# A change to a kernel

A Trainium2 kernel in raw Bass. Each change is traced through the code before it is run; then its result is given, and at the end why.

## The inputs

From the reference program:

~~~python
D_MODEL = 2048
BATCH = 1
SEQ = 256
DEPTH = 1
D_RNN = 2048
RNN_BLOCKS = 16
RNN_BLOCK_W = D_RNN // RNN_BLOCKS
CONV_W = 4
LRU_C = 8.0
HEAD_DIM = 128
HEADS_PER_GROUP = 8
DILATED_GROUPS = ((128, 1), (512, 4), (2048, 16))
N_GROUPS = len(DILATED_GROUPS)
N_ATTN_HEADS = N_GROUPS * HEADS_PER_GROUP
D_QKV = N_ATTN_HEADS * HEAD_DIM
D_ATTN_OUT = HEADS_PER_GROUP * HEAD_DIM
ATTN_BLOCK = 128
ROPE_THETA = 500000.0
ROT_DIM = HEAD_DIM // 4
NORM_EPS = 1e-6
SPLIT_SIZES = (D_RNN, D_RNN, D_QKV, D_QKV, D_QKV, D_ATTN_OUT, D_MODEL, D_MODEL)
D_IN_TOTAL = 2 * D_RNN + 3 * D_QKV + D_ATTN_OUT + 2 * D_MODEL
DEPTH_2 = 2
CTX_LEN = 256
GRID_W = 64
D_MIX = D_MODEL
ATT_WIDTH = D_MIX // 2
POOL_WIDTH = D_MIX // 4
CONV_WIDTH = D_MIX - ATT_WIDTH - POOL_WIDTH
ATT_HEADS = 8
ATT_HD = ATT_WIDTH // (2 * ATT_HEADS)
ATT_VD = 2 * ATT_HD
POOL_WINDOWS = (2, 4, 8, 16)
POOL_GROUPS = len(POOL_WINDOWS)
POOL_GD = POOL_WIDTH // POOL_GROUPS
CONV_K = 31
Q_BLOCK = 128
EPS = 1e-6
def setup_inputs(seed=0):
    out = dict(first_inputs(seed))
    for name, value in second_inputs(seed + 1).items():
        if name != "x":
            out[name + "_2"] = value
    return out
def setup_inputs(seed=0):
    import zlib
    import numpy as np
    out = dict(_drawn_inputs(seed))
    spreads = {}
    factors = {'b_rg': 8.0,
     'b_ig': 8.0,
     'ln_post_g': 3.881,
     'b_mod_2': 4.352,
     'norm_g_2': 5.092,
     'lambda_q1_2': 6.335,
     'lambda_k1_2': 6.06,
     'lambda_q2_2': 7.448,
     'lambda_k2_2': 64.0,
     'subln_g_2': 23.649,
     'pool_scale_2': 8.0,
     'b_dw_2': 34.087,
     'conv_ln_g_2': 32.185,
     'conv_ln_b_2': 64.0}
    for name, (base, spread) in spreads.items():
        noise = np.random.default_rng([zlib.crc32(name.encode()), seed]).standard_normal(out[name].shape)
        drawn = base * np.exp(spread * noise) if base else spread * noise
        out[name] = jnp.asarray(drawn.astype(out[name].dtype))
    for name, factor in factors.items():
        out[name] = (out[name] * factor).astype(out[name].dtype)
    return out
~~~

## The kernel

This version passes the check below. Parts that the changes do not touch are left out, as marked.

~~~python
from collections import namedtuple
from contextlib import ExitStack
import math
import concourse.bass as bass
from concourse import mybir
F32 = mybir.dt.float32
F32R = mybir.dt.float32r
ALU = mybir.AluOpType
ACT = mybir.ActivationFunctionType
AX = mybir.AxisListType
ds = bass.ds
P = 128
T = 256
NT = T // P
D = 2048
KT = D // P
CH = 512
EPS = 1e-6
D_RNN = 2048
HG = 8
# ... lines 21 to 35 left out
NCH = D // CH
# ... lines 37 to 41 left out
HP = H2 // 2
# ... lines 43 to 50 left out
SCALE2 = float(D // 2 // (2 * H2)) ** -0.5
STRAIGHT = 4
# ... lines 53 to 136 left out
        first = AT[h][2 * x.values * t]
# ... lines 138 to 155 left out
class Chain:
    def __init__(self, sem):
        self.sem, self.base, self.n = sem, 0, 0
    def link(self, ins):
        ins.then_inc(self.sem, 1)
        self.n += 1
        return self.base + self.n
    def wait(self, eng, value=None):
        eng.wait_ge(self.sem, self.base + self.n if value is None else value)
    def enter(self, step, per):
        self.first = self.base + self.n
# ... lines 167 to 171 left out
def build_program(nc, t, out):
    with ExitStack() as ctx:
        KB = 1024
        base = nc.sbuf_base + (-nc.sbuf_base) % 64
        def at(name, off, shape, dt=F32):
            return nc.alloc_sbuf_tensor_at(name, shape, dt, offset=base + off)
# ... lines 178 to 199 left out
        o_hi = at("o_hi", regO, [P, HG, T], F32R)
        o_lo = at("o_lo", regO + 8 * KB, [P, HG, T], F32R)
# ... lines 202 to 252 left out
        sm = at("sm", cm + 4096, [P, 64])
# ... lines 254 to 276 left out
        vc = at("vc", regO + 8 * KB, [P, NT, H2 * P])
        H = KB // 2
# ... lines 279 to 288 left out
        qkT2 = at("qkT2", rt + 57 * H, [P, 2, CH])
        prb = at("prb", rt + 65 * H, [P, 4, CH])
        prb_r = turned_view("prb", rt + 65 * H, [P, 4, CH])
        aT = at("aT", rt + 81 * H, [P, 8, P])
        o2s = at("o2s", rt + 89 * H, [P, 2, NT, P])
        rtmp2 = at("rtmp2", rt + 93 * H, [P, NT, CH])
        kcs = at("kcs", rt + 101 * H, [P, 2, T])
# ... lines 296 to 334 left out
        X = [ctx.enter_context(nc.psum_tensor(f"aux{a}", [P, CH], F32)) for a in range(4)]
        LNPRE, CONVW, CONVB, BRG, BIG = 0, 16, 80, 96, 112
# ... lines 337 to 345 left out
        roped, qkT_ps, qkT_sb, scores_ps, masked, negmax, probs = (
            sem(n) for n in ("roped", "qkT_ps", "qkT_sb", "scores_ps", "masked", "negmax", "probs"))
        pT_ps, pT_sb, pv_ps, og_ready, oT_ps, oT_hi, oT_lo = (
# ... lines 349 to 361 left out
            def at(self, name, value):
                use = self.use - (name == "roped")
                return self.sems[name], self.totals[name] * use + value
# ... lines 365 to 376 left out
        WHOLE = dict(
# ... lines 378 to 381 left out
            aT_ps=H2, aT_sb=2 * H2, pv_ps=H2, o_sb=H2, sq=2 * H2, ms=HP, sd=HP, og=4 * HP, oT_ps=HP, o_hi=HP, o_lo=HP,
# ... lines 383 to 509 left out
        def _(sp):
# ... lines 511 to 513 left out
            def tokens(m):
# ... lines 515 to 658 left out
                def link(ins):
                    nonlocal n
                    ins.then_inc(S["win"], 1)
                    n += 1
                    pool.wait_ge(*S.at("win", n))
# ... lines 664 to 685 left out
                        pool.tensor_copy(kcs[:, :, :], kc[:, 2 * p:2 * p + 2, :]).then_inc(S["keys_r"], 4)
# ... lines 687 to 749 left out
        def _(pe):
            def turn(dst, src):
                return pe.transpose(dst.bitcast(F32R), src, ident[:, :])
# ... lines 753 to 771 left out
            def scores(p, g):
                for h in range(2):
                    pe.wait_ge(qkT_sb, 6 * p + 2 * g + h + 1)
                    x = X[h]
                    pe.matmul(x[:, 0:P], qkT[:, h, 0:P], qkT[:, h, 2 * P:3 * P], start=True, stop=True)
                    pe.matmul(x[:, P:3 * P], qkT[:, h, P:2 * P], qkT[:, h, 2 * P:4 * P],
                              start=True, stop=True).then_inc(scores_ps, 1)
# ... lines 779 to 789 left out
            def pv(p, h):
                pe.wait_ge(pT_sb, 2 * p + h + 1)
                if h == 0:
                    pe.wait_ge(masked, 6 * p + 6)
                else:
                    pe.wait_ge(og_ready, 2 * p + 1)
                hs = slice(h * P, (h + 1) * P)
                o = X[2][:, P:2 * P]
                for g in range(NG):
                    pe.matmul(o, pT[:, 3 * g], vt[:, g, 0, hs], start=g == 0, stop=g == NG - 1)
                o = X[2][:, 2 * P:3 * P]
                for g in range(NG):
                    pe.matmul(o, pT[:, 3 * g + 1], vt[:, g, 0, hs], start=g == 0, stop=False)
                    last = pe.matmul(o, pT[:, 3 * g + 2], vt[:, g, 1, hs], start=False, stop=g == NG - 1)
                last.then_inc(pv_ps, 1)
            def t_o(p):
                pe.wait_ge(og_ready, 2 * p + 2)
                pe.wait_ge(pT_sb, 2 * p + 2)
                for h in range(2):
                    for m in range(NT):
                        last = turn(X[2][:, (2 * h + m) * P:(2 * h + m + 1) * P], og_r[:, m, h, :])
                last.then_inc(oT_ps, 1)
# ... lines 812 to 973 left out
            def context_keys(s):
                S = ST[s]
                q = QA(s)
                for c in range(4):
                    if c >= 2:
                        pe.wait_ge(*S.at("ev_act", c - 1))
                        pe.wait_ge(*S.at("ev_dve", c - 1))
                    else:
                        pair_free(s, c)
                    for g in range(8):
# ... lines 984 to 987 left out
                        if c in (1, 2) and g == 4:
                            pe.wait_ge(*S.at("ev_act", c))
                            pe.wait_ge(*S.at("ev_dve", c))
# ... lines 991 to 993 left out
            def stream(s):
# ... lines 995 to 999 left out
                def t_qk(p, first):
                    if rotary:
                        pe.wait_ge(*S.at("roped", 8 * (p + 1)))
                    else:
                        pe.wait_ge(*S.at("ev_dve", STRAIGHT + 2 * p + 1))
                        pe.wait_ge(*S.at("ev_act", STRAIGHT + 2 * p + 1))
                    for h in range(2):
# ... lines 1007 to 1014 stand in the diff
                        last.then_inc(S["qkT_ps"], 1)
                def scores(p, h):
                    if h == 0:
                        pe.wait_ge(*S.at("qkT_sb", 4 * p + 4))
                        pe.wait_ge(*S.at("keys_r", 4 * p + 4))
                        pe.wait_ge(*S.at("o_sb", 2 * p))
                    else:
                        pe.wait_ge(*S.at("aT_sb", 4 * p + 2))
                        pe.wait_ge(*S.at("o_hi", p))
                        pe.wait_ge(*S.at("o_lo", p))
# ... lines 1025 to 1040 stand in the diff
                        pe.wait_ge(*S.at("o_sb", 2 * p))
                    for m in range(NT):
                        for k in range(nk):
                            last = turn(X[m + h][:, k * P:(k + 1) * P], prb_r[:, m, k * P:(k + 1) * P])
                    last.then_inc(S["aT_ps"], 1)
                def pv(p, h):
                    pe.wait_ge(*S.at("aT_sb", 4 * p + 2 * h + 2))
                    if h == 0:
                        pe.wait_ge(*S.at("prob", 8 * p + 8))
                    else:
                        pe.wait_ge(*S.at("o_sb", 2 * p + 1))
                    pe.wait_ge(*S.at("ev_act", STRAIGHT + 2 * p + 2))
                    pe.wait_ge(*S.at("ev_dve", STRAIGHT + 2 * p + 2))
                    for m in range(NT):
                        for k in range(nk):
                            own = s != 0 and k < 2
                            v = vg[:, k, h * P:(h + 1) * P] if own else vc[:, k % 2, ds(256 * p + P * h, P)]
                            last = pe.matmul(X[3][:, (2 * h + m) * P:(2 * h + m + 1) * P], aT[:, 4 * m + k], v,
                                             start=k == 0, stop=k == nk - 1)
                    last.then_inc(S["pv_ps"], 1)
                def t_o(p):
                    pe.wait_ge(*S.at("og", 4 * p + 4))
                    for h in range(2):
                        for m in range(NT):
                            last = turn(X[2][:, (2 * h + m) * P:(2 * h + m + 1) * P], og2_r[:, h, m])
                    last.then_inc(S["oT_ps"], 1)
                q = QA(s)
                for n in range(32):
                    mod_visit(q + n)
                    if n == 20:
                        pe.wait_ge(*S.at("ev_dve", 2))
                        eight(0, stg_r, 0).then_inc(S["uT_ps"], 1)
                    if n == 28:
                        pe.wait_ge(*S.at("ev_dve", 3))
                        pe.wait_ge(*S.at("ev_act", 3))
# ... lines 1076 to 1078 left out
                    if g == 0 and c >= 2:
                        pe.wait_ge(*S.at("ev_act", c - 1))
                        pe.wait_ge(*S.at("ev_dve", c - 1))
                    elif g == 0:
                        pair_free(s, c)
                    products(pe, q, n, (c + flip) % 2, 2 * g, a_hi, a_lo, g == 0, g == 7)
                def iteration(p, level):
                    q = QP(s, p)
                    for n in range(SGP):
                        mod_visit(q + n)
                        if level == 0:
                            if n == 8:
                                pe.wait_ge(*S.at("ev_dve", 4))
                                pe.wait_ge(*S.at("up_r", 2))
                                eight(0, stg2_r, 0).then_inc(S["gpT_ps"], 1)
                                pe.wait_ge(*S.at("win", 12))
                                pe.wait_ge(*S.at("pool_in", 32))
                                pe.wait_ge(*S.at("up_r", 2))
                                if s:
                                    pe.wait_ge(mod_chunk, len(SUMS) - (s == 1))
                                for g in range(4):
# ... lines 1100 to 1106 stand in the diff
                                pe.wait_ge(*S.at("prob", 8 * (p - 1) + 4))
                                t_o(p - 2)
                            if n == 7:
                                scores(p - 1, 1)
                            if n == 12:
                                t_probs(p - 1, 1)
# ... lines 1113 to 1122 stand in the diff
                            pe.wait_ge(*S.at("ev_dve", STRAIGHT + 2 * p + (c - 1)))
                        products(pe, q, n, (c + flip) % 2, 2 * g, a_hi, a_lo, g == 0, g == 7)
                iteration(0, 0)
                iteration(1, 1)
                for p in range(2, HP):
                    iteration(p, 2)
                q, p = QT(s), HP - 1
# ... lines 1130 to 1136 stand in the diff
                        pe.wait_ge(*S.at("ev_act", EV))
                        pe.wait_ge(*S.at("ev_dve", EV))
                        for m in range(NT):
# ... lines 1140 to 1161 stand in the diff
                            tokens = slice(m * P, (m + 1) * P)
                            for k in range(4):
                                pe.matmul(X[m][:, :], c_hi[:, k, tokens], wpw_hi[region][:, k], start=k == 0, stop=False)
                                pe.matmul(X[m][:, :], c_lo[:, k, tokens], wpw_hi[region][:, k], start=False, stop=False)
                                last = pe.matmul(X[m][:, :], c_hi[:, k, tokens], wpw_lo[region][:, k], start=False, stop=k == 3)
                        last.then_inc(S["pw_ps"], 1)
                        t_o(p)
# ... lines 1169 to 1176 left out
                    if n < 8:
                        if n == 0:
                            pe.wait_ge(*S.at("ev_act", EV - 1))
                            pe.wait_ge(*S.at("ev_dve", EV - 1))
                        products(pe, q, n, flip, 2 * n, a_hi, a_lo, n == 0, n == 7)
                        continue
                    c, j = OUT_ORDER[n - 8]
                    if j == 0:
# ... lines 1185 to 1187 left out
                        elif c == 1:
                            pe.wait_ge(*S.at("ev_act", EV + 1))
                            pe.wait_ge(*S.at("ev_dve", EV + 1))
                        else:
                            pe.wait_ge(*S.at("res", 2 * NT * (c - 2) + NT))
                    if j in (2, 3):
                        pe.wait_ge(*S.at("o_hi", j + 1))
# ... lines 1195 to 1210 left out
        def _(act):
# ... lines 1212 to 1255 left out
            def softmax_exp(p):
                for h in range(2):
# ... lines 1258 to 1260 left out
                    act.activation(v0, v0, ACT.Exp, bias=small[:, 8 + 2 * h:9 + 2 * h],
                                   accum_out=small[:, 12 + 2 * h:13 + 2 * h]).then_inc(probs, 1)
                    act.activation(v1, v1, ACT.Exp, bias=small[:, 9 + 2 * h:10 + 2 * h],
                                   accum_out=small[:, 13 + 2 * h:14 + 2 * h]).then_inc(probs, 1)
# ... lines 1265 to 1279 left out
            def gate_sigmoids(p, rest):
                act.wait_ge(gates_ps, 2 * p + 1 + rest)
                for kind, j in [(1, 2), (1, 3)] if rest else [(0, 0), (0, 1), (0, 2), (0, 3), (1, 0), (1, 1)]:
                    bank = X[j // 2] if kind == 0 else X[2 - j // 2 * 2]
                    act.activation((ra, ib)[kind][:, j], bank[:, (j % 2) * T:(j % 2 + 1) * T], ACT.Sigmoid,
                                   bias=cols_a[:, ds((BRG, BIG)[kind] + 4 * p + j, 1)]).then_inc(gates_sb, 1)
# ... lines 1286 to 1412 left out
            def context_keys(s):
                S = ST[s]
                q = QA(s)
                for n in range(32):
# ... lines 1417 to 1426 left out
                    if n in (15, 23):
# ... lines 1428 to 1431 left out
                        for j in range(2):
                            act.activation(kc[:, 4 * c + 2 * j:4 * c + 2 * j + 2, :], pair_of(X[j], 0), ACT.Copy).then_inc(S["kT_sb"], 1)
                    if n == 27:
                        act.wait_ge(split_used, STR_SG[s] + 24)
                        act.wait_ge(mod_rows, rows_after(11, 4))
                        act.activation(vc[:, 1, 0:CH], acc[0][1][:, :], ACT.Copy).then_inc(S["ev_act"], 1)
            def stream(s):
# ... lines 1439 to 1444 left out
                def qkT_copy(p):
                    for h in range(2):
                        act.wait_ge(*S.at("qkT_ps", 2 * p + h + 1))
                        act.wait_ge(*S.at("sc_ps", 2 * p))
                        if s == 1 and p == 0 and h == 0:
                            act.wait_ge(mod_rows, OPS_BEFORE[11])
                        if s:
                            act.activation(kq_hi[h][:, 0:2 * T], X[h][:, :], ACT.Copy).then_inc(S["qkT_sb"], 1)
                            continue
                        if p == 0 and h == 0:
                            act.wait_ge(mod_rows, rows_after(9, 2))
                        act.activation(qkT2[:, h, 0:T], X[h][:, 0:T], ACT.Copy).then_inc(S["qkT_sb"], 1)
                        dst = kc[:, ds(2 * p + h, 1), :].rearrange("p a c -> p (a c)")
                        act.activation(dst, X[h][:, T:2 * T], ACT.Copy).then_inc(S["qkT_sb"], 1)
                    if s:
                        act.wait_ge(*(ST[0].at("qkT_sb", 2 * H2) if s == 1 else ST[2].at("kT_sb", 4)))
                        for h in range(2):
                            act.activation(kq_hi[h][:, 2 * T:], kc[:, 2 * p + h, :], ACT.Copy).then_inc(S["qkT_sb"], 1)
                def exps(p, h):
                    act.wait_ge(*S.at("nmax", 2 * p + h + 1))
                    act.wait_ge(*S.at("aT_ps", 2 * p + h))
# ... lines 1466 to 1471 stand in the diff
                    for m in range(NT):
                        act.activation(aT[:, 4 * m:4 * m + nk], X[m + h][:, 0:nk * P].rearrange("p (b c) -> p b c", b=nk),
                                       ACT.Copy).then_inc(S["aT_sb"], 1)
                def squares(p):
                    act.wait_ge(*S.at("o_sb", 2 * p + 2))
                    for h in range(2):
                        for m in range(NT):
                            act.activation(og2[:, h, m], o2s[:, h, m], ACT.Square,
                                           accum_out=sm[:, 24 + 2 * h + m:25 + 2 * h + m]).then_inc(S["sq"], 1)
                def roots(p):
                    act.wait_ge(*S.at("ms", p + 1))
                    act.activation(sm[:, 32:36], sm[:, 28:32], ACT.Sqrt).then_inc(S["sd"], 1)
                def o_high(p):
# ... lines 1485 to 1487 left out
                    act.activation(b_hi[:, ds(2 * p, 2), :], pair_of(X[2], 0), ACT.Copy).then_inc(S["o_hi"], 1)
                def vg_read(p, last):
                    act.wait_ge(split_used, HEAD_SG[s] + 16 + SGP * p)
                    act.wait_ge(*S.at("og", 4 * p))
                    act.wait_ge(*S.at("pv_ps", 2 * p))
                    for m in range(NT):
                        act.activation(vg[:, m, 256:512], pair[1][m][:, 256:512], ACT.Sigmoid).then_inc(S["vsig"], 1)
                    dst = vc[:, 1, ds(256 * p, 256)] if s == 0 else vg[:, 1, 0:256]
                    act.activation(dst, pair[1][1][:, 0:256], ACT.Copy).then_inc(S["ev_act"], 1)
                q = QA(s)
                for n in range(32):
                    hi(act, q, n)
                    if s == 0 and n == 3:
                        act.wait_ge(split_used, STR_SG[0])
                        act.activation(y_tc[:, 1, CH * (NCH - 1):], acc[1][1][:, :], ACT.Copy).then_inc(y_act, 1)
# ... lines 1503 to 1522 left out
                    if n == 18:
# ... lines 1524 to 1527 left out
                        act.activation(stg2[:, 1], pair[1][1][:, :], ACT.Sigmoid).then_inc(S["ev_act"], 1)
                    if n == 24:
                        act.wait_ge(*S.at("uT_ps", 1))
                        for j in range(2):
                            act.activation(upad[:, 2 * j:2 * j + 2, PADW:PADW + T], pair_of(X[j], 0), ACT.Copy).then_inc(S["upad_r"], 1)
                    if n == 26:
                        done(3)
                        act.activation(stg[:, 1], pair[0][1][:, :], ACT.Copy).then_inc(S["ev_act"], 1)
                    if n == 31:
                        act.wait_ge(*S.at("upT_ps", 1))
                        for j in range(2):
                            act.activation(upl[:, 2 * j:2 * j + 2, PADW:PADW + T], pair_of(X[j], 0), ACT.Copy).then_inc(S["up_r"], 1)
                def iteration(p, level):
                    q = QP(s, p)
                    for n in range(SGP):
                        hi(act, q, n)
                        if level == 0:
                            if n == 2:
                                done(4)
                                act.activation(stg2[:, 0], pair[1][0][:, :], ACT.Sigmoid)
                                act.activation(stg2[:, 1], pair[1][1][:, :], ACT.Sigmoid).then_inc(S["ev_act"], 1)
                            if n == 10:
                                act.wait_ge(*S.at("gpT_ps", 1))
                                for j in range(2):
                                    act.activation(gp[:, 2 * j:2 * j + 2, :], pair_of(X[j], 0), ACT.Copy).then_inc(S["gp_r"], 1)
                            if n == 13:
                                act.wait_ge(*S.at("yp", 4))
                                act.activation(b_hi[:, 8:12, :], win_a[:, :, 0:T], ACT.Copy).then_inc(S["yp_hi"], 1)
                        if level >= 1:
                            if level >= 2 and n == 1:
                                roots(p - 2)
# ... lines 1559 to 1572 stand in the diff
                            act.wait_ge(*S.at("qkT_ps", 2 * p))
                            act.activation(qk2[:, 1], pair[0][1][:, :], ACT.Copy).then_inc(S["ev_act"], 1)
                        if n == 15:
                            qkT_copy(p)
                            if level >= 1:
                                squares(p - 1)
# ... lines 1579 to 1581 left out
                    iteration(p, 2)
                q, p = QT(s), HP - 1
                for n in range(TAIL):
                    hi(act, q, n)
                    if n == 0:
                        roots(p - 1)
# ... lines 1588 to 1602 stand in the diff
                            act.activation(cT[:, 2 * j:2 * j + 2, :], pair_of(pair[1][j], 0), ACT.Copy).then_inc(S["cT_sb"], 1)
                        act.wait_ge(*S.at("cT_sb", 2))
                        for j in range(4):
                            g, b = LNG + 4 * l + j, LNB + 4 * l + j
                            i = act.activation(lnsig[:, j], cT[:, j], ACT.Sigmoid, scale=cols_b[:, g:g + 1], bias=cols_b[:, b:b + 1])
                        i.then_inc(S["conv_act"], 1)
                    if n == 10:
                        act.wait_ge(split_used, TAIL_SG[s] + 8)
                        act.activation(stg[:, 0], pair[0][0][:, :], ACT.Sigmoid)
                        act.activation(stg[:, 1], pair[0][1][:, :], ACT.Sigmoid).then_inc(S["ev_act"], 1)
                    if n == 11:
                        aT_copy(p, 1)
                    if n == 12:
                        act.wait_ge(*S.at("ln_y", 1))
                        act.activation(c_hi[:, :, :], cT[:, :, :], ACT.Copy).then_inc(S["conv_act"], 1)
                        act.wait_ge(*S.at("pw_in", 64))
                        for j in range(2):
                            act.activation(wpw_hi[region][:, 2 * j:2 * j + 2, :], wpw[region][:, 2 * j:2 * j + 2, :],
                                           ACT.Copy).then_inc(S["conv_act"], 1)
# ... lines 1622 to 1627 left out
                    if n == 19:
# ... lines 1629 to 1631 left out
                        elif s == 1:
                            act.wait_ge(gate_out, 16 * 10)
                        for j in range(2):
                            act.activation(b_hi[:, 12 + 2 * j:14 + 2 * j, :], pair_of(X[j], 0), ACT.Copy).then_inc(S["yc_hi"], 1)
# ... lines 1636 to 1641 left out
            def final_squares(c):
                act.wait_ge(*ST[3].at("res", 2 * NT * (c + 1)))
                cs = slice(CH * c, CH * (c + 1))
                for m in range(NT):
                    i = 24 + NT * c + m
                    act.activation(squares_out[1][:, m, cs], xo[:, m, cs], ACT.Square,
                                   accum_out=small[:, i:i + 1]).then_inc(ss_ready, 1)
# ... lines 1649 to 1668 left out
        def _(dve):
# ... lines 1670 to 1765 left out
            def row_max(p):
                dve.wait_ge(masked, 6 * p + 6)
                for h in range(2):
                    step.link(dve.tensor_reduce(small[:, 8 + 2 * h:9 + 2 * h], s_sb[:, h, :, 0:P], AX.XY, ALU.max, negate=True))
                    dve.tensor_reduce(small[:, 9 + 2 * h:10 + 2 * h], s_sb[:, h, :, P:3 * P], AX.XY, ALU.max,
                                      negate=True).then_inc(negmax, 1)
# ... lines 1772 to 2076 left out
                        dve.tensor_copy(stg[:, 0], acc[c % 2][0][:, :]).then_inc(S["ev_dve"], 1)
                    if n == 27:
                        dve.wait_ge(split_used, STR_SG[s] + 24)
                        dve.tensor_copy(vc[:, 0, 0:CH], acc[0][0][:, :]).then_inc(S["ev_dve"], 1)
            def stream(s, last_stage_end):
# ... lines 2082 to 2087 left out
                def rope(p):
                    dve.wait_ge(tables_in, 16 * 9)
                    dve.wait_ge(*S.at("ev_act", STRAIGHT + 2 * p + 1))
                    dve.wait_ge(*S.at("ev_dve", STRAIGHT + 2 * p + 1))
# ... lines 2092 to 2094 left out
                    step.wait(dve)
                    step.link(dve.tensor_tensor(v, v, cos, ALU.mult))
                    step.wait(dve)
                    half = lambda x, i: x[:, :, :].rearrange("p m (b c) -> p (m b) c", c=32)[:, :, 16 * i:16 * i + 16]
                    dve.tensor_tensor(half(qk2, 0), half(qk2, 0), half(rtmp2, 1), ALU.subtract).then_inc(S["roped"], 4)
                    dve.tensor_tensor(half(qk2, 1), half(qk2, 1), half(rtmp2, 0), ALU.add).then_inc(S["roped"], 4)
                def qk_low(p):
                    if p == 0:
                        dve.wait_ge(*S.at("gpT_ps", 1))
                    for h in range(2):
                        dve.wait_ge(*S.at("qkT_sb", 4 * p + h + 1))
                        dve.wait_ge(*S.at("sc_ps", 2 * p))
                        dve.tensor_tensor(kq_lo[h][:, 0:2 * T], X[h][:, :], kq_hi[h][:, 0:2 * T].bitcast(F32),
                                          ALU.subtract).then_inc(S["keys_r"], 1)
                def maxima(p, h):
                    dve.wait_ge(*S.at("sc_ps", 2 * p + h + 1))
                    for b in range(4):
                        step.link(dve.tensor_reduce(sm[:, 8 + b:9 + b], X[b][:, 0:nk * P], AX.X, ALU.max, negate=True))
                    step.wait(dve)
                    dve.tensor_scalar(sm[:, 12:16], sm[:, 8:12], SCALE2, None, ALU.mult).then_inc(S["nmax"], 1)
                def mix(p, h):
                    dve.wait_ge(*S.at("prob", 8 * p + 4 * h + 4))
                    step.link(dve.reciprocal(sm[:, 22:24], sm[:, 18:20]))
                    step.link(dve.scalar_tensor_tensor(out=sm[:, 52 + 2 * h:54 + 2 * h], in0=sm[:, 16:18], scalar=EPS, in1=sm[:, 16:18],
                                                       op0=ALU.mult, op1=ALU.mult))
                    step.wait(dve)
                    step.link(dve.scalar_tensor_tensor(out=sm[:, 22:24], in0=sm[:, 22:24], scalar=sm[:, 4:5], in1=sm[:, 16:18],
                                                       op0=ALU.mult, op1=ALU.mult))
                    step.wait(dve)
# ... lines 2124 to 2129 stand in the diff
                def means(p):
                    dve.wait_ge(*S.at("sq", 4 * p + 4))
                    dve.scalar_tensor_tensor(out=sm[:, 28:32], in0=sm[:, 24:28], scalar=1.0 / P, in1=sm[:, 52:56],
                                             op0=ALU.mult, op1=ALU.add).then_inc(S["ms"], 1)
                def gate_o(p):
                    dve.wait_ge(*S.at("sd", p + 1))
                    step.link(dve.reciprocal(sm[:, 36:40], sm[:, 32:36]))
                    step.wait(dve)
                    for h in range(2):
                        for m in range(NT):
                            dve.scalar_tensor_tensor(out=og2[:, h, m], in0=o2s[:, h, m], scalar=sm[:, 36 + 2 * h + m:37 + 2 * h + m],
                                                     in1=vg[:, m, 256 + P * h:256 + P * (h + 1)], op0=ALU.mult, op1=ALU.mult).then_inc(S["og"], 1)
                def o_low(p):
                    dve.wait_ge(*S.at("o_hi", p + 1))
                    k = ds(2 * p, 2)
                    dve.tensor_tensor(b_lo[:, k, :], pair_of(X[2]), b_hi[:, k, :].bitcast(F32), ALU.subtract).then_inc(S["o_lo"], 1)
                def vg_read(p):
                    dve.wait_ge(*S.at("vsig", 2 * p + 2))
                    dve.wait_ge(*S.at("ev_act", STRAIGHT + 2 * p + 2))
                    for m in range(NT):
                        step.link(dve.tensor_tensor(vg[:, m, 256:512], vg[:, m, 256:512], pair[1][m][:, 256:512], ALU.mult))
                    dst = vc[:, 0, ds(256 * p, 256)] if s == 0 else vg[:, 0, 0:256]
                    step.link(dve.tensor_copy(dst, pair[1][0][:, 0:256]))
                    step.wait(dve)
# ... lines 2154 to 2158 left out
                    i.then_inc(S["ev_dve"], 1)
# ... lines 2160 to 2178 left out
                for n in range(32):
# ... lines 2180 to 2189 left out
                        dve.tensor_copy(vc[:, 0, CH:2 * CH], acc[1][0][:, :]).then_inc(ST[2]["ev_dve"], 1)
# ... lines 2191 to 2194 left out
                        dve.tensor_copy(stg[:, 0], pair[0][0][:, :]).then_inc(S["ev_dve"], 1)
                    if n == 19:
                        dve.wait_ge(*S.at("ev_act", 2))
                        dve.wait_ge(*S.at("ev_dve", 1))
                        dve.tensor_tensor(stg[:, :, :], stg[:, :, :], stg2[:, :, :], ALU.mult).then_inc(S["ev_dve"], 1)
                    if n == 26:
                        done(3)
                        dve.wait_ge(*S.at("uT_ps", 1))
                        dve.tensor_copy(stg[:, 0], pair[0][0][:, :]).then_inc(S["ev_dve"], 1)
                    if n >= TAP_START:
                        taps(n - TAP_START)
                def iteration(p, level):
                    q = QP(s, p)
                    for n in range(SGP):
                        lo(dve, q, n)
                        mod_sides(q + n)
                        if level == 0:
                            if n == 3:
                                dve.wait_ge(*S.at("ev_act", 4))
                                step.link(dve.tensor_tensor(stg2[:, 0], stg2[:, 0], pair[1][0][:, :], ALU.mult))
                                dve.tensor_tensor(stg2[:, 1], stg2[:, 1], pair[1][1][:, :], ALU.mult).then_inc(S["ev_dve"], 1)
# ... lines 2216 to 2226 left out
                                dve.tensor_tensor(b_lo[:, 8:12, :], win_a[:, :, 0:T], b_hi[:, 8:12, :].bitcast(F32),
                                                  ALU.subtract).then_inc(S["yp_lo"], 1)
                        if level >= 1:
                            if level >= 2 and n == 0:
                                means(p - 2)
# ... lines 2232 to 2250 stand in the diff
                            dve.tensor_copy(qk2[:, 0], pair[0][0][:, :]).then_inc(S["ev_dve"], 1)
                            if not rotary:
                                dve.wait_ge(*S.at("ev_dve", STRAIGHT + 2 * p + 1))
                        if n == 12:
                            if rotary:
# ... lines 2256 to 2262 stand in the diff
                iteration(1, 1)
                for p in range(2, HP):
                    iteration(p, 2)
                def conv_norm(n):
                    if n == 5:
# ... lines 2268 to 2270 left out
                        step.wait(dve)
                        for m in range(NT):
                            dve.bn_aggr(sm[:, 48 + 2 * m:50 + 2 * m], bns[:, m]).then_inc(S["bn"], 1)
                        dve.wait_ge(*S.at("bn", 2))
                        var = sm[:, 48:52].rearrange("p (m v) -> p m v", v=2)[:, :, 1]
                        dve.tensor_scalar(sm[:, 40:42], var, EPS, None, ALU.add).then_inc(S["bn"], 1)
                    if n == 6:
                        dve.wait_ge(*S.at("ln_sd", 1))
                        seq(dve.reciprocal(sm[:, 46:48], sm[:, 44:46]))
                        for m in range(NT):
                            i = dve.tensor_scalar(tcy[:, m], pair[1][m][:, :], sm[:, 48 + 2 * m:49 + 2 * m], sm[:, 46 + m:47 + m],
                                                  ALU.subtract, ALU.mult)
                            step.link(i) if m == 0 else i.then_inc(S["ln_n"], 1)
                    if n == 10:
                        dve.wait_ge(*S.at("cT_sb", 2))
                        for j in range(4):
                            g, b = LNG + 4 * l + j, LNB + 4 * l + j
                            i = dve.tensor_scalar(cz[:, j], cT[:, j], cols_b[:, g:g + 1], cols_b[:, b:b + 1], ALU.mult, ALU.add)
                            step.link(i) if j < 3 else i.then_inc(S["ln_z"], 1)
                    if n == 11:
                        dve.wait_ge(*S.at("conv_act", 1))
                        step.wait(dve)
                        dve.wait_ge(*S.at("ln_z", 1))
                        dve.tensor_tensor(cT[:, :, :], cz[:, :, :], lnsig[:, :, :], ALU.mult).then_inc(S["ln_y"], 1)
                def residual(c):
# ... lines 2296 to 2298 left out
                    cs = slice(CH * c, CH * (c + 1))
# ... lines 2300 to 2302 left out
                    for m in range(NT):
                        dve.tensor_tensor(xo[:, m, cs], xo[:, m, cs], ytmp[:, m], ALU.add).then_inc(S["res"], 1)
# ... lines 2305 to 2309 left out
                q, p = QT(s), HP - 1
                for n in range(TAIL):
                    lo(dve, q, n)
                    mod_sides(q + n)
                    if n == 0:
# ... lines 2315 to 2331 stand in the diff
                        dve.wait_ge(*S.at("ev_act", EV + 1))
# ... lines 2333 to 2339 stand in the diff
                    if n in (13, 14):
                        j = n - 13
                        dve.wait_ge(*S.at("conv_act", j + 3))
                        dve.tensor_tensor(wpw_lo[region][:, 2 * j:2 * j + 2, :], wpw[region][:, 2 * j:2 * j + 2, :],
                                          wpw_hi[region][:, 2 * j:2 * j + 2, :].bitcast(F32), ALU.subtract).then_inc(S["pw_lo"], 1)
# ... lines 2345 to 2348 left out
                    if n == 17:
                        dve.wait_ge(*S.at("pw_ps", 1))
                        dve.wait_ge(*S.at("ev_dve", EV + 1))
# ... lines 2352 to 2355 left out
                    if n == 19:
                        for j in range(2):
                            dve.wait_ge(*S.at("yc_hi", j + 1))
                            k = slice(12 + 2 * j, 14 + 2 * j)
# ... lines 2360 to 2381 left out
            sums = small[:, 24:24 + NT * NCH].rearrange("p (c m) -> p m c", m=NT)
# ... lines 2383 to 2392 left out
def constants():
    import numpy as np
    pos = np.arange(T, dtype=np.float32)
    inv = np.exp(np.float32(-math.log(500000.0)) * np.arange(16, dtype=np.float32) * np.float32(2.0 / 32)).astype(np.float32)
# ... lines 2397 to 2448 left out
~~~

## The check

Each version is built for the chip and then run in the instruction-level simulator with its race detector on. The run must end, and the outputs must be finite and agree with the reference within bounds. A version can fail by a data race, a semaphore race, a deadlock, NaN or inf, wrong values, a read of memory that it has not written, or a refusal by the build. The simulator fills memory that was never written with NaN and refuses most reads of bytes that still belong to an earlier tile.

## Change 1, to the kernel above

~~~diff
--- before.py
+++ after.py
@@ -1007,8 +1007,9 @@
                         if h == 0 and first:
                             pe.wait_ge(*S.at("gp_r", 2))
                             pe.wait_ge(*S.at("yp", 4))
-                        if h == 1 and not first:
+                        if h == (0 if s == 0 else 1) and not first:
                             pe.wait_ge(*S.at("aT_sb", 4 * p))
+                            pe.wait_ge(*S.at("prob", 8 * p))
                         for j in range(2):
                             for m in range(NT):
                                 last = turn(X[h][:, (2 * j + m) * P:(2 * j + m + 1) * P], qk2_r[:, m, (2 * j + h) * P:(2 * j + h + 1) * P])
@@ -1025,16 +1026,43 @@
                     parts = ((kq_hi[h], kq_hi[h]), (kq_hi[h], kq_lo[h]), (kq_lo[h], kq_hi[h]))
                     for m in range(NT):
                         tokens = slice(m * P, (m + 1) * P)
-                        if s == 0:
-                            for comp in range(2):
-                                r = slice(64 * comp, 64 * comp + 64)
-                                last = pe.matmul(X[2 * comp + m][:, 0:T], qkT2[r, h, tokens], kcs[r, h, :], start=True, stop=True)
-                            continue
                         for i, (q_part, k_part) in enumerate(parts):
                             for comp in range(2):
                                 r = slice(64 * comp, 64 * comp + 64)
                                 last = pe.matmul(X[2 * comp + m][:, :], q_part[r, tokens], k_part[r, T:3 * T], start=i == 0, stop=i == 2)
                     last.then_inc(S["sc_ps"], 1)
+                def scores_both(p):
+                    pe.wait_ge(*S.at("qkT_sb", 4 * p + 4))
+                    pe.wait_ge(*S.at("keys_r", 4 * p + 4))
+                    pe.wait_ge(*S.at("o_sb", 2 * p))
+                    if p >= 2:
+                        pe.wait_ge(*S.at("o_hi", p - 1))
+                        pe.wait_ge(*S.at("o_lo", p - 1))
+                    for h in range(2):
+                        for m in range(NT):
+                            for comp in range(2):
+                                r = slice(64 * comp, 64 * comp + 64)
+                                last = pe.matmul(X[2 * comp + m][:, h * T:(h + 1) * T], qkT2[r, h, m * P:(m + 1) * P], kcs[r, h, :],
+                                                 start=True, stop=True)
+                    last.then_inc(S["sc_ps"], 2)
+                def t_probs_both(p):
+                    pe.wait_ge(*S.at("mixed", 4 * p + 4))
+                    for m in range(NT):
+                        for h in range(2):
+                            for k in range(2):
+                                last = turn(X[m][:, (2 * h + k) * P:(2 * h + k + 1) * P], prb_r[:, m, h * T + k * P:h * T + (k + 1) * P])
+                    last.then_inc(S["aT_ps"], 2)
+                def pv_both(p):
+                    pe.wait_ge(*S.at("aT_sb", 4 * p + 4))
+                    pe.wait_ge(*S.at("prob", 8 * p + 8))
+                    pe.wait_ge(*S.at("ev_act", STRAIGHT + 2 * p + 2))
+                    pe.wait_ge(*S.at("ev_dve", STRAIGHT + 2 * p + 2))
+                    for h in range(2):
+                        for m in range(NT):
+                            for k in range(2):
+                                last = pe.matmul(X[3][:, (2 * h + m) * P:(2 * h + m + 1) * P], aT[:, 4 * m + 2 * h + k],
+                                                 vc[:, k, ds(256 * p + P * h, P)], start=k == 0, stop=k == 1)
+                    last.then_inc(S["pv_ps"], 2)
                 def t_probs(p, h):
                     pe.wait_ge(*S.at("mixed", 4 * p + 2 * h + 2))
                     if h == 1:
@@ -1100,7 +1128,15 @@
                                     last = pe.matmul(X[2 + g // 2][:, (g % 2) * T:(g % 2 + 1) * T], wpl[:, g],
                                                      upl[:, g, PADW:PADW + T], start=True, stop=True)
                                 last.then_inc(S["pool_ps"], 1)
-                        if level >= 1:
+                        if s == 0 and level >= 1:
+                            if level >= 2 and n == 7:
+                                pe.wait_ge(*S.at("prob", 8 * p))
+                                t_o(p - 2)
+                            if n == 7:
+                                t_probs_both(p - 1)
+                            if n == 12:
+                                pv_both(p - 1)
+                        elif level >= 1:
                             if n == 5:
                                 t_probs(p - 1, 0)
                             if level >= 2 and n == 5:
@@ -1113,10 +1149,10 @@
                                 pv(p - 1, 0)
                         if n == (14 if level else 13):
                             t_qk(p, level == 0)
-                        if level >= 1 and n == 14:
+                        if s and level >= 1 and n == 14:
                             pv(p - 1, 1)
                         if n == 15:
-                            scores(p, 0)
+                            scores(p, 0) if s else scores_both(p)
                         c, g = n // 8, n % 8
                         if g == 0:
                             pe.wait_ge(*S.at("ev_act", STRAIGHT + 2 * p + (c - 1)))
@@ -1130,7 +1166,7 @@
                 for n in range(TAIL - (LAST if s == 3 else 0)):
                     mod_visit(q + n)
                     if n == 3:
-                        pe.wait_ge(*S.at("prob", 8 * p + 4))
+                        pe.wait_ge(*S.at("prob", 8 * p + (4 if s else 8)))
                         t_o(p - 1)
                     if n == 3:
                         pe.wait_ge(*S.at("conv", 4))
@@ -1140,22 +1176,22 @@
                             for j in range(4):
                                 last = turn(acc[1 - flip][m][:, j * P:(j + 1) * P], cacc_r[:, j, m * P:(m + 1) * P])
                         last.then_inc(S["cb_ps"], 1)
-                    if n == 4:
+                    if s and n == 4:
                         t_probs(p, 0)
                     if n == 6:
-                        scores(p, 1)
+                        scores(p, 1) if s else t_probs_both(p)
                     if n == 7:
                         pe.wait_ge(*S.at("ln_n", 1))
                         for j in range(4):
                             for m in range(NT):
                                 last = turn(acc[1 - flip][j // 2][:, (2 * (j % 2) + m) * P:(2 * (j % 2) + m + 1) * P], tcy_r[:, m, j * P:(j + 1) * P])
                         last.then_inc(S["cT_ps"], 1)
-                    if n == 8:
+                    if s and n == 8:
                         pv(p, 0)
-                    if n == 10:
+                    if s and n == 10:
                         t_probs(p, 1)
                     if n == 12:
-                        pv(p, 1)
+                        pv(p, 1) if s else pv_both(p)
                     if n == 16:
                         pe.wait_ge(*S.at("pw_lo", 3))
                         for m in range(NT):
@@ -1466,6 +1502,19 @@
                     for b in range(4):
                         act.activation(prb[:, b, 0:nk * P], X[b][:, 0:nk * P], ACT.Exp, bias=sm[:, 12 + b:13 + b], scale=SCALE2,
                                        accum_out=sm[:, 16 + b:17 + b]).then_inc(S["prob"], 1)
+                def exps_both(p):
+                    act.wait_ge(*S.at("nmax", 2 * p + 2))
+                    act.wait_ge(*S.at("aT_ps", 2 * p))
+                    for h in range(2):
+                        for b in range(4):
+                            act.activation(prb[:, b, h * T:(h + 1) * T], X[b][:, h * T:(h + 1) * T], ACT.Exp,
+                                           bias=sm[:, 56 + 2 * b + h:57 + 2 * b + h], scale=SCALE2,
+                                           accum_out=sm[:, 16 - 4 * h + b:17 - 4 * h + b]).then_inc(S["prob"], 1)
+                def aT_copy_both(p):
+                    act.wait_ge(*S.at("aT_ps", 2 * p + 2))
+                    act.wait_ge(*S.at("pv_ps", 2 * p))
+                    for m in range(NT):
+                        act.activation(aT[:, 4 * m:4 * m + 4], X[m][:, :].rearrange("p (b c) -> p b c", b=4), ACT.Copy).then_inc(S["aT_sb"], 2)
                 def aT_copy(p, h):
                     act.wait_ge(*S.at("aT_ps", 2 * p + h + 1))
                     act.wait_ge(*S.at("pv_ps", 2 * p + h))
@@ -1559,14 +1608,14 @@
                             if n == 2:
                                 vg_read(p - 1, False)
                             if n == 3:
-                                exps(p - 1, 0)
-                            if level >= 2 and n == 6:
+                                exps(p - 1, 0) if s else exps_both(p - 1)
+                            if level >= 2 and n == (6 if s else 8):
                                 o_high(p - 2)
-                            if n == 7:
-                                aT_copy(p - 1, 0)
-                            if n == 10:
+                            if n == (7 if s else 9):
+                                aT_copy(p - 1, 0) if s else aT_copy_both(p - 1)
+                            if s and n == 10:
                                 exps(p - 1, 1)
-                            if n == 14:
+                            if s and n == 14:
                                 aT_copy(p - 1, 1)
                         if n == 11:
                             act.wait_ge(split_used, HEAD_SG[s] + 8 + SGP * p)
@@ -1588,15 +1637,16 @@
                     if n == 1:
                         vg_read(p, True)
                     if n == 2:
-                        exps(p, 0)
+                        exps(p, 0) if s else exps_both(p)
                     if n == 4:
                         o_high(p - 1)
                     if n == 5:
-                        aT_copy(p, 0)
+                        if s:
+                            aT_copy(p, 0)
                         act.wait_ge(*S.at("bn", 3))
                         act.activation(sm[:, 44:46], sm[:, 40:42], ACT.Sqrt).then_inc(S["ln_sd"], 1)
                     if n == 8:
-                        exps(p, 1)
+                        exps(p, 1) if s else aT_copy_both(p)
                     if n == 9:
                         act.wait_ge(*S.at("cT_ps", 1))
                         for j in range(2):
@@ -2124,6 +2174,31 @@
                     for m in range(NT):
                         dve.scalar_tensor_tensor(out=prb[:, m, 0:nk * P], in0=prb[:, 2 + m, 0:nk * P], scalar=sm[:, 22 + m:23 + m],
                                                  in1=prb[:, m, 0:nk * P], op0=ALU.mult, op1=ALU.add).then_inc(S["mixed"], 1)
+                def maxima_both(p):
+                    dve.wait_ge(*S.at("sc_ps", 2 * p + 2))
+                    for b in range(4):
+                        step.link(dve.tensor_reduce(sm[:, 56 + 2 * b:58 + 2 * b], X[b][:, :].rearrange("p (h c) -> p h c", h=2), AX.X,
+                                                    ALU.max, negate=True))
+                    step.wait(dve)
+                    dve.tensor_scalar(sm[:, 56:64], sm[:, 56:64], SCALE2, None, ALU.mult).then_inc(S["nmax"], 2)
+                def mix_both(p):
+                    for h in range(2):
+                        inv, sums = sm[:, 22 - 12 * h:24 - 12 * h], 16 - 4 * h
+                        dve.wait_ge(*S.at("prob", 8 * p + 4 * h + 4))
+                        step.link(dve.reciprocal(inv, sm[:, sums + 2:sums + 4]))
+                        step.link(dve.scalar_tensor_tensor(out=sm[:, 52 + 2 * h:54 + 2 * h], in0=sm[:, sums:sums + 2], scalar=EPS,
+                                                           in1=sm[:, sums:sums + 2], op0=ALU.mult, op1=ALU.mult))
+                        step.wait(dve)
+                        step.link(dve.scalar_tensor_tensor(out=inv, in0=inv, scalar=sm[:, 4:5], in1=sm[:, sums:sums + 2],
+                                                           op0=ALU.mult, op1=ALU.mult))
+                        step.wait(dve)
+                        for m in range(NT):
+                            dve.scalar_tensor_tensor(out=prb[:, m, h * T:(h + 1) * T], in0=prb[:, 2 + m, h * T:(h + 1) * T],
+                                                     scalar=sm[:, 22 - 12 * h + m:23 - 12 * h + m], in1=prb[:, m, h * T:(h + 1) * T],
+                                                     op0=ALU.mult, op1=ALU.add).then_inc(S["mixed"], 1)
+                def o_copy_both(p):
+                    dve.wait_ge(*S.at("pv_ps", 2 * p + 2))
+                    dve.tensor_copy(o2s[:, :].rearrange("p h m c -> p (h m c)"), X[3][:, :]).then_inc(S["o_sb"], 2)
                 def o_copy(p, h):
                     dve.wait_ge(*S.at("pv_ps", 2 * p + h + 1))
                     dve.tensor_copy(o2s[:, h].rearrange("p m c -> p (m c)"), X[3][:, T * h:T * h + T]).then_inc(S["o_sb"], 1)
@@ -2232,19 +2307,21 @@
                             if level >= 2 and n == 1:
                                 gate_o(p - 2)
                             if n == 2:
-                                maxima(p - 1, 0)
+                                maxima(p - 1, 0) if s else maxima_both(p - 1)
                             if n == 3:
                                 vg_read(p - 1)
-                            if n == 4:
+                            if s and n == 4:
                                 mix(p - 1, 0)
-                            if level >= 2 and n == 7:
+                            if s == 0 and n == 5:
+                                mix_both(p - 1)
+                            if level >= 2 and n == (7 if s else 9):
                                 o_low(p - 2)
-                            if n == 9:
+                            if s and n == 9:
                                 maxima(p - 1, 1)
-                            if n == 11:
+                            if s and n == 11:
                                 mix(p - 1, 1)
                             if n == 13:
-                                o_copy(p - 1, 0)
+                                o_copy(p - 1, 0) if s else o_copy_both(p - 1)
                         if n == 10:
                             dve.wait_ge(split_used, HEAD_SG[s] + 8 + SGP * p)
                             dve.wait_ge(*S.at("qkT_ps", 2 * p))
@@ -2256,7 +2333,7 @@
                                 rope(p)
                         if s and n == 15:
                             qk_low(p)
-                        if level >= 1 and n == 15:
+                        if s and level >= 1 and n == 15:
                             o_copy(p - 1, 1)
                         taps(32 - TAP_START + SGP * p + n)
                 iteration(0, 0)
@@ -2315,17 +2392,19 @@
                         means(p - 1)
                         gate_o(p - 1)
                     if n == 1:
-                        maxima(p, 0)
+                        maxima(p, 0) if s else maxima_both(p)
                     if n == 2:
                         vg_read(p)
-                    if n == 3:
+                    if s and n == 3:
                         mix(p, 0)
+                    if s == 0 and n == 4:
+                        mix_both(p)
                     if n == 5:
                         o_low(p - 1)
                     conv_norm(n)
-                    if n == 7:
+                    if s and n == 7:
                         maxima(p, 1)
-                    if n == 9:
+                    if s and n == 9:
                         mix(p, 1)
                         o_copy(p, 0)
                     if n == 11:
@@ -2333,7 +2412,7 @@
                         step.link(dve.tensor_tensor(stg[:, 0], stg[:, 0], pair[0][0][:, :], ALU.mult))
                         dve.tensor_tensor(stg[:, 1], stg[:, 1], pair[0][1][:, :], ALU.mult).then_inc(S["ev_dve"], 1)
                     if n == 12:
-                        o_copy(p, 1)
+                        o_copy(p, 1) if s else o_copy_both(p)
                     if n == 13:
                         dve.wait_ge(*S.at("conv_act", 2))
                         dve.tensor_tensor(c_lo[:, :, :], cT[:, :, :], c_hi[:, :, :].bitcast(F32), ALU.subtract).then_inc(S["pw_lo"], 1)
~~~

### Trace

1. Hunks in order.
- PE `t_qk`: for s == 0 the `aT_sb` wait moves to h == 0; a `prob` 8p wait is added for every stream. Banks X[0], X[1].
- PE `scores`: s == 0 branch removed. New `scores_both` (X[0..3], `sc_ps` +2), `t_probs_both` (X[0], X[1], `aT_ps` +2), `pv_both` (X[3], `pv_ps` +2).
- PE iteration: for s == 0, `t_o` and `t_probs_both` at n=7, `pv_both` at 12, `scores_both` at 15.
- PE tail: `t_o(p-1)` at 3 after `prob` 8p+8, `t_probs_both` at 6, `pv_both` at 12.
- ACT: `exps_both` (prb, sm 12:20, bias sm 56:64) and `aT_copy_both`; visits 3, 8, 9; tail 2, 8.
- DVE: `maxima_both`, `mix_both`, `o_copy_both`; visits 2, 5, 9 (`o_low`), 13; tail 1, 4, 12.

2. Shapes. `prb` is [P,4,512], so `h*T:(h+1)*T` fits. `aT` is [P,8,P]; `aT_copy_both` writes 4m..4m+3, at most block 7. Its source X[m] holds four 128-column blocks numbered 2h+k, and `pv_both` reads `4*m+2*h+k`: the same numbering. `sm` is [P,64]; slot 56+2b+h reaches 63. The reduce takes X[b] as [P,2,256] to [P,2] at 56+2b, matching the bias index. `prb` occupies rt+65H to 81H, where `aT` begins; `aT` ends at 89H, where `o2s` begins. No printed neighbour overlaps.

3. Counts for HP=4, H2=8 (two heads per pair). `aT_ps` 2 per pair = 8 = H2. `aT_sb` two increments of 2 per pair = 16 = 2*H2. `pv_ps` and `o_sb` 2 per pair = 8. `prob` 8 and `mixed` 4 per pair match the waits 8p+8 and 4p+4. `nmax` and `sc_ps` rise by 2, waited at 2p+2. The step closes by arithmetic.

4. `scores_both` in PSUM. The order is h, m, comp. X[0], X[1] come only from rows 0–63, X[2], X[3] only from rows 64–127, so no bank receives writes of two row tiles. Does the second `start=True` (h=1) spoil h=0 in the same bank? The Trainium skill's PSUM page says `first_mm` clears bits, not data, and each of these groups is a single matmul. h=0's numbers stay. In `pv_both` k is innermost, so each group in X[3] closes before the next starts.

5. Bank reuse in iteration p=2, s=0. `scores_both(1)` filled X[0..3] at n=15 of iteration 1. DVE n=2 `maxima_both(1)` waits `sc_ps` 4; ACT n=3 `exps_both(1)` waits `nmax` 4 and raises `prob` to 16. PE n=7 waits `prob` 8*2=16, then `t_o(0)` writes X[2]: both readers are finished. `t_probs_both(1)` waits `mixed` 8, raised after `prob` 16, then writes X[0], X[1]. Free.
 PE n=12: `pv_both(1)` waits `aT_sb` 8, `prob` 16 and writes X[3]; its older reader `o_copy_both(0)` was covered by `o_sb` 2 in `scores_both(1)`. Free.
 PE n=14: `t_qk(2)` overwrites X[0] at h=0. Is ACT still copying `aT` out of X[0]? Now h == 0 waits `aT_sb` 8, both copies of pair 1. The moved wait closes this.
 PE n=15: `scores_both(2)` waits `qkT_sb` 12, `o_sb` 4, `o_hi` 1, `o_lo` 1. X[0], X[1] are drained by `qkT_copy`, X[3] by `o_copy_both(1)`, X[2] by `o_high(0)` and `o_low(0)`.

6. First trips. Iteration 0 enters neither branch; `scores_both(0)` follows `t_qk(0, True)`, which waited `gp_r` 2 and `yp` 4, covering the pool sums in X[2], X[3]. Iteration 1: `t_probs_both(0)` waits `mixed` 4, which follows `prob` 8; no `t_o`. The `o_hi` condition is skipped for p=1, correctly: no output transpose has run in this stream.

7. The tail, p=3. PE n=3 waits `prob` 32 and writes X[2] by `t_o(2)`. n=6 waits `mixed` 16. n=12 waits `aT_sb` 16. At n=16 the pointwise products write X[0], X[1]: `aT_copy_both(3)` had finished by the n=12 wait. Then `t_o(3)` writes X[2]. The removed `scores(p, 1)` used to wait `o_hi` and `o_lo`; is `o_low(2)` finished? `t_o(3)` waits `og` 16, raised by DVE instructions after `o_low(2)` at n=5, and `o_low` itself waited `o_hi` 3. The Trainium skill gives VectorE a strict FIFO, so the later increment covers the earlier read. Closed.

8. SBUF hazards. `exps_both(p)` overwrites `prb` after `aT_ps` 2p, so the transposes of pair p-1 have read it. That same wait implies `mixed` 4p, which follows the reads of sm[12:20]. While DVE mixes h=0 (sm 16:20, prb columns 0:256), ACT writes sm 12:16 and columns 256:512: disjoint. The scratch sm[10:12] and sm[22:24] are linked, and `step.wait` stands before each read. sm[56:64] is rewritten by `maxima_both(p)` after DVE itself waited `prob` 8p in `mix_both(p-1)`; every bias read is over. The four reductions are linked and waited before the scaling.
 `aT` is rewritten after `pv_ps` 2p. `qkT2` is rewritten after `sc_ps` 2p. `squares(p-1)` writes `og2` after `o_sb` 2p, which follows `pv_ps` 2p and so the earlier `t_o(p-2)` on PE, whose matmuls complete in order. sm[52:56] is read by `means(p-2)` at n=0, before `mix_both(p-1)` at n=5.

9. Deadlock in an iteration: maxima (DVE 2) → exps (ACT 3) → mix (DVE 5) → `t_o`, `t_probs_both` (PE 7) → `o_high` (ACT 8), `aT_copy_both` and `o_low` (9) → `pv_both` (PE 12) → `o_copy_both` (DVE 13). Each consumer sits at a later visit than its producer. `o_high` trails `t_o` by one visit, as 6 trailed 5 before. Tail: DVE 1, ACT 2, PE 3 with ACT 4 and DVE 5; DVE 4, PE 6, ACT 8, PE 12, DVE 12. The last shares a visit, but `pv_both` stands ahead of `products` of visit 12, and `o_copy(p, 1)` had the same spacing. The bodies of `hi` and `lo` are left out, but no tighter gap than before appears.

10. Streams s > 0: the added `prob` 8p wait in `t_qk(p)` at PE n=14 needs `exps(p-1, 1)` at ACT n=10, fed by DVE n=9 and PE n=7. No cycle. Their other calls stay behind `if s`, including `mix(p, 1); o_copy(p, 0)` at tail n=9.

11. Bytes new to stream 0 are prb columns 256:512, the aT blocks 2, 3, 6 and 7, and sm 56:64. `qkT_copy` waits `mod_rows` before its first write, so older data lived near there. The users of those addresses and the Pool waits before the `kcs` copy are among the omitted lines; nothing printed puts a live buffer on them. Values: `mix_both` mixes each head's exponentials with factors from its own sums (16:20 and 12:16), with the lambda factor sm[4:5] used as before, and `o2s` order h, m matches X[3].

12. Weighing: no printed line gives a race, a miscount or a cycle. The riskiest access is `t_qk`'s write of X[0] at n=14 after `t_probs_both` used that bank; the relocated `aT_sb` 4p wait at h == 0 closes it. Next is X[2] in the tail, closed by `og` 16. What remains is unseen aliasing of newly used bytes. The forecast is a pass.

Verdict before the run: it passes the check (chance of passing: 84 in 100).

### Result

The version failed with a data race.

~~~text
PsumBankConflict: PSUM bank conflict (core 0): PE WRITE(aux0) and the earlier Activation READ(aux0) both use PSUM bank 4, partitions 0-31, and nothing orders them: the earlier instruction is Activation instruction #979 and engine PE is only synchronized with Activation instructions through #977.
Prior Instruction I-17876 : ACT Activation wait:S[s_pv_ps]>=8 out=[dt.float32@aT_176_set:[[1024, 128], [1, 512]]] in=[dt.float32@aux0_set:[[512, 128], [1, 512]], 0, 1, 0] func=ActivationFunctionType.Copy  update:S[s_aT_sb]++1
Current Instruction I-11195 :  PE Matmult wait:S[s_o_lo]>=4 out=[dt.float32@aux0_set:[[512, 128], [1, 512]]] in=[dt.float32r@kq_hi1_181_set+256:[[768, 64], [1, 512]], dt.float32r@kq_hi1_181_set:[[768, 64], [1, 128]]] start_tensor_calc=True stop_tensor_calc=False tile_size=(64, 128) tile_position=(0, 0) 
~~~

## Trying a fix

The write is PE's first matmul of `scores(0, 1)` in stream 1 (`kq_hi1`, `o_lo` 4). The earlier read is ACT's first copy of `aT_copy(0, 0)` there, whose own wait is `pv_ps` 8. PE should be held by `aT_sb` at 16 + 2 = 18. Stream 0 must therefore leave 16, and four calls of `aT_copy_both` already add 4 each. But the ACT tail still runs `aT_copy(p, 1)` at n == 11 for every stream. Its waits are met in stream 0, so it adds 2 more: 18 stands before stream 1 copies anything. The change added `aT_copy_both` at n == 8 without guarding this old call. Guarding the call drops both the surplus increments and the copies. The other replaced calls printed are guarded.

~~~diff
--- before.py
+++ after.py
@@ -1661,5 +1661,5 @@
                         act.activation(stg[:, 0], pair[0][0][:, :], ACT.Sigmoid)
                         act.activation(stg[:, 1], pair[0][1][:, :], ACT.Sigmoid).then_inc(S["ev_act"], 1)
-                    if n == 11:
+                    if s and n == 11:
                         aT_copy(p, 1)
                     if n == 12:
~~~

Stream 0 then raises `aT_sb` by exactly 16, so stream 1's wait for 18 needs both copies of `aT_copy(0, 0)` before X[0] is overwritten. Later streams start from correct multiples too. In stream 0 nothing needs the dropped copy: `pv_both(3)` waits for 16, reached at ACT n == 8. No new wait or byte is added. The remaining risk is a second fault in later streams or in unseen users of sm 56:64, which the early stop hid. Chance of passing: 88 in 100.

The patched version passed the check.

The pass confirms that the surplus count was the fault and that no second one hid behind it in the check, the feared clash over `sm` 56:64 included; the patched version was not run on a chip. The guard cures the fault, adds no wait and gives up nothing of the change: the dropped copies only rewrote blocks of `aT` after `pv_both(3)` had read them. The printed lines show no other place to mend.

## Why change 1 failed

A wait for at least a count proves an event only while no increment outside those that it counts can arrive before the last of them and stand in for one of them. Each wait on `aT_sb` here adds its value to the declared total of the earlier streams, `self.totals[name] * use + value`, so the surplus of stream 0 stood in for the copies that stream 1 counted. In the original kernel the same call supplied the second half of pair 3.

A chip could be harmed (not run): the Trainium skill's PSUM page says a TensorE write overlapping a ScalarE read in one bank and quadrant raises `PSUM_COLLISION`, and the reader mostly gets wrong data.

The trace in hindsight. Step 3 went wrong: "`aT_sb` two increments of 2 per pair = 16" counted only the new `aT_copy_both` and never listed the old ACT tail calls. No step visited the tail's `aT_copy(p, 1)`, printed unguarded outside the diff hunks. The diff guards `aT_copy(p, 0)` in the tail and `aT_copy(p - 1, 1)` in the iteration, so a search for every caller of `aT_copy` shows the one left over.

Step 10 examined streams s > 0 only for a cycle, and its "Their other calls stay behind `if s`" was false: `aT_copy(p, 1)` in the ACT tail had no such guard and so still ran at s == 0. It also never started stream 1 with the semaphore value that stream 0 leaves. Step 9's "no tighter gap than before appears" was false for the same call: in stream 0 its wait for `pv_ps` 7 at ACT n == 11 was now met only by `pv_both(3)` at PE n == 12, where `pv(3, 0)` at PE n == 8 had met it before. That made no deadlock, because `pv_both` stands ahead of `products` of visit 12. Step 12's "no printed line gives a race, a miscount or a cycle" rested on that count. The `t_qk` wait on `aT_sb`, which step 12 named as closing the riskiest access, stands unchanged in the patched version.

To carry over. When a change replaces per-head steps by merged ones in one stream only, list every remaining caller of the old helpers on each engine, including callers outside the diff. Then sum each semaphore over the stream against its declared total, because a surplus that harms nothing in its own stream can release the next stream's waits early.
